# A change to a kernel

A Trainium2 kernel in Tile for eight cores. Each change is traced through the code before it is run; then its result is given, and at the end why.

## The inputs

From the reference program:

~~~python
D_MODEL = 1024
BATCH = 1
SEQ = 1024
DEPTH = 1
CHUNK = 64
Q_BLOCK = 128
HEAD_DIM = 64
MIX_WIDTH = D_MODEL
A_WIDTH = MIX_WIDTH // 2
B_WIDTH = MIX_WIDTH - A_WIDTH
A_HEADS = A_WIDTH // HEAD_DIM
B_HEADS = B_WIDTH // HEAD_DIM
KV_LATENT = 128
IDX_HEADS = 4
IDX_DIM = 32
TOPK_MAX = 256
NUM_BUCKETS = 32
MAX_DISTANCE = 128
ROPE_BASE = 10000.0
RMS_EPS = 1e-6
GN_EPS = 1e-5
FFN_HIDDEN = ((-(-(8 * D_MODEL) // 3) + 255) // 256) * 256
IN_SIZES = [A_WIDTH, KV_LATENT, IDX_HEADS * IDX_DIM, IDX_DIM, IDX_HEADS,
            B_WIDTH, B_WIDTH, B_WIDTH, B_WIDTH]
IN_WIDTH = sum(IN_SIZES)
IN_OFFSETS = [int(o) for o in np.cumsum(IN_SIZES)[:-1]]
kernel_name = "hybrid_dsa_retention_chunk_causal"
_drawn_inputs = setup_float32
def setup_float32(seed: int = 0) -> dict:
    key = jax.random.key(0)
    ks = jax.random.split(key, 20)
    f32 = jnp.float32
    def nrm(k, shape, fan_in):
        return jax.random.normal(k, shape, f32) * fan_in ** -0.5
    def gain(k, shape):
        return 1.0 + 0.02 * jax.random.normal(k, shape, f32)
    return {
        "x": jax.random.normal(ks[0], (BATCH, SEQ, D_MODEL), f32),
        "norm1_w": gain(ks[1], (DEPTH, D_MODEL)),
        "w_in": nrm(ks[2], (DEPTH, D_MODEL, IN_WIDTH), D_MODEL),
        "q_norm_w": gain(ks[3], (DEPTH, HEAD_DIM)),
        "k_norm_w": gain(ks[4], (DEPTH, HEAD_DIM)),
        "kv_norm_w": gain(ks[5], (DEPTH, KV_LATENT)),
        "w_uk": nrm(ks[6], (DEPTH, KV_LATENT, HEAD_DIM), KV_LATENT),
        "w_uv": nrm(ks[7], (DEPTH, KV_LATENT, HEAD_DIM), KV_LATENT),
        "rel_bias": 0.1 * jax.random.normal(ks[8], (NUM_BUCKETS, A_HEADS), f32),
        "ret_gn_w": gain(ks[9], (DEPTH, B_WIDTH)),
        "ret_gn_b": 0.02 * jax.random.normal(ks[10], (DEPTH, B_WIDTH), f32),
        "w_out": nrm(ks[11], (DEPTH, MIX_WIDTH, D_MODEL), MIX_WIDTH),
        "norm2_w": gain(ks[12], (DEPTH, D_MODEL)),
        "w_gate": nrm(ks[13], (DEPTH, D_MODEL, FFN_HIDDEN), D_MODEL),
        "w_up": nrm(ks[14], (DEPTH, D_MODEL, FFN_HIDDEN), D_MODEL),
        "w_down": nrm(ks[15], (DEPTH, FFN_HIDDEN, D_MODEL), FFN_HIDDEN),
    }
def setup_float32(seed=0):
    import zlib
    import numpy as np
    out = dict(_drawn_inputs(seed))
    spreads = {}
    factors = {'q_norm_w': 8.0,
     'k_norm_w': 8.0,
     'kv_norm_w': 8.0,
     'rel_bias': 8.0,
     'ret_gn_w': 31.586,
     'ret_gn_b': 29.857,
     'norm2_w': 13.065}
    for name, (base, spread) in spreads.items():
        noise = np.random.default_rng([zlib.crc32(name.encode()), seed]).standard_normal(out[name].shape)
        drawn = base * np.exp(spread * noise) if base else spread * noise
        out[name] = __import__('jax').numpy.asarray(drawn.astype(out[name].dtype))
    for name, factor in factors.items():
        out[name] = (out[name] * factor).astype(out[name].dtype)
    return out
def setup_inputs():
    return {k: jnp.asarray(v).astype(jnp.bfloat16) for k, v in setup_float32(0).items()}
~~~

## The kernel

This version passes the check below. Parts that the changes do not touch are left out, as marked.

~~~python
import numpy as np
import ml_dtypes
import concourse.bass as bass
import concourse.tile as tile
from concourse.masks import make_identity
from concourse import mybir
from concourse.libnrt import PhysicalAddress, get_dma_mask_from_physical, logical_to_physical_core_id
A = mybir.AluOpType
F = mybir.ActivationFunctionType
AX = mybir.AxisListType
f32 = mybir.dt.float32
bf16 = mybir.dt.bfloat16
RG = [list(range(8))]
EPS = 1e-6
GN_EPS = 1e-5
NEG = -1.0e30
BAD = -1.0e9
RAMP = 0.9e-24
NPASS = 9
NF = 2816
def input_shard_spec():
    return {"x": (None, ("core_a", "core_b", "hbm"), None)}
def _tables():
# ... lines 24 to 53 left out
    D = np.zeros((128, 8, 128))
    for h in range(8):
        D[:, h] = np.where(i[None] >= p[:, None], np.exp((i[None] - p[:, None]).clip(0) * lg[h]), 0) / 8.0
    QD = np.zeros((128, 4, 128))
# ... lines 58 to 71 left out
def _route(logical, phys, node):
    rank = logical % 8
    on = [logical_to_physical_core_id(logical - rank + r, node, trn_type="TRN2") for r in range(8)]
    assert on[rank] == phys
    masks = [get_dma_mask_from_physical(p, on[0]) for p in on]
    return rank, PhysicalAddress.from_phys(on[0], node_id=node), masks[rank], sum(bin(m).count("1") for m in masks[1:])
def kernel(tc, ins, outs):
    nc = tc.nc
    V, S, G, T, SP = nc.vector, nc.scalar, nc.gpsimd, nc.tensor, nc.sync
# ... lines 81 to 85 left out
    tb_d = nc.dram_tensor("t_bias", [8, 768], bf16, kind="Internal")
# ... lines 87 to 91 left out
    def bvec(name, n):
        ap = ins[name]
        return bass.AP(ap.tensor if hasattr(ap, "tensor") else ap, 0, [[0, 128], [1, n]])
    def dep(a, b, sync=True):
        tc.add_manual_dep(
            a.ins, b.ins.name,
            mybir.DependencyInfo(
                mybir.DependencyClass.Sync if sync else mybir.DependencyClass.NoSync,
                mybir.DependencyReason.DATA), reason="order")
    with tc.sbuf_pool(name="wbig", bufs=1) as WP, tc.sbuf_pool(name="per", bufs=1) as P, \
            tc.sbuf_pool(name="wk", bufs=2) as K, tc.psum_pool(name="ps", bufs=1) as PS:
        def pa(name):
            return PS.tile([128, 1024], f32, name=name, tag="A", bufs=2)
        def pb(name, shape, dt=f32):
            return PS.tile(shape, dt, name=name, tag="B", bufs=2)
        def pr_(name, shape, dt=f32):
            return PS.tile(shape, dt, name=name, tag="R", bufs=2)
        NT = [(0, 512), (512, 1024), (1024, 1536), (1536, 2048), (2048, 2560), (2560, 2816)]
        U0 = 45632
        O0 = U0 + 45056
        WIN = WP.tile([128, 8, 2852], bf16, name="WIN", offset=0)
        WOUT = WP.tile([128, 8, 1024], bf16, name="WOUT", offset=O0)
        WU = [WP.tile([128, 8, b - a], bf16, name="WU%d" % i, offset=U0 + i * 8192) for i, (a, b) in enumerate(NT)]
        WG = [WP.tile([128, 8, b - a], bf16, name="WG%d" % i, offset=i * 8192) for i, (a, b) in enumerate(NT)]
        WDA = [WP.tile([128, 16, 256], bf16, name="WDA%d" % c, offset=(c // 2) * 8192 + (U0 if c % 2 else 0)) for c in range(4)]
        WDB = [WP.tile([128, 6, 256], bf16, name="WDB%d" % c, offset=16384 + (c % 2) * 3072 + (U0 if c // 2 else 0)) for c in range(4)]
        LB = WP.tile([128, 8, 1024], bf16, name="LB", offset=U0 + 24576)
        RL = [WP.tile([128, 1024], f32, name="RL%d" % i, offset=U0 + 24576 + i * 4096) for i in range(4)]
        PC = [(0, 256), (256, 512), (512, 768), (768, 1024)]
        EVO = [WP.tile([128, 8, b - a], bf16, name="EVO%d" % i, offset=O0 + a * 16) for i, (a, b) in enumerate(PC)]
        with tc.manual_schedule(engines={mybir.EngineType.PE, mybir.EngineType.Activation, mybir.EngineType.DVE, mybir.EngineType.Pool}):
            def rsq(out, in0, add, tmp, n=1):
                V.tensor_scalar(out=tmp, in0=in0, scalar1=add, scalar2=None, op0=A.add)
                G.tensor_tensor(out=out, in0=tmp, in1=mh[:, 0:n], op=A.pow)
            last = [None]
            def ld(out, in_, gate=None):
                d = SP.dma_start(out=out, in_=in_)
                if last[0] is not None:
                    dep(d, last[0], False)
                if gate is not None:
                    dep(d, gate)
                last[0] = d
                return d
            def ldw(src, a, b, gate=None):
                return ld(WIN[:, :, a:b], src[:, :, a:b], gate)
            x = P.tile([128, 1024], bf16, name="x")
            ld(x[:], ins["x"][0])
            cb = P.tile([128, 1920], bf16, name="cb")
            cbi = P.tile([128, 128], bf16, name="cbi")
            make_identity(nc, cbi[:])
            vec = P.tile([8, 128], bf16, name="vec")
            vec2 = P.tile([9, 128], bf16, name="vec2")
# ... lines 144 to 148 left out
            wz = K.tile([128, 512], bf16, name="wz", tag="pe")
            V.memset(wz[:], 0.0)
            mh = P.tile([128, 8], f32, name="mh")
            V.memset(mh[:], -0.5)
            act0 = P.tile([128, 1], f32, name="act0")
            S.activation(out=act0[:], in_=mh[:, 0:1], func=F.Exp)
            wkv = P.tile([128, 128], bf16, name="wkv")
# ... lines 156 to 159 left out
            per = P.tile([128, 144], f32, name="per")
            ld(per[:], per_d[bass.ds(pid_sp * 128, 128), :])
            base = K.tile([128, 1024], f32, name="base", tag="sc")
            ld(base[:], base_d[bass.ds(pid_sp * 128, 128), :])
            knw = P.tile([128, 64], bf16, name="knw")
            ld(knw[:], bvec("k_norm_w", 64))
            rb = P.tile([32, 8], bf16, name="rb")
            ld(rb[:], ins["rel_bias"][:, :])
            oh = K.tile([32, 768], bf16, name="oh", tag="zf2")
            ld(oh[:], oh_d[:, :])
            qnw = P.tile([128, 64], bf16, name="qnw")
# ... lines 171 to 177 left out
            EVIK = P.tile([96, 15, 128], bf16, name="EVIK", tag="evik")
            EVK = P.tile([128, 15, 194], bf16, name="EVK", tag="evk")
            EVU = P.tile([128, 8, 256], bf16, name="EVU", tag="evu")
            ones = P.tile([128, 128], bf16, name="ones")
# ... lines 182 to 185 left out
            skv = P.tile([128, 194], bf16, name="skv")
            kaug = P.tile([128, 128], bf16, name="kaug")
            qaug = P.tile([128, 8, 128], bf16, name="qaug")
# ... lines 189 to 194 left out
            pid0 = P.tile([128, 1], f32, name="pid0")
            V.tensor_copy(out=pid0[:], in_=mh[:, bass.ds(pid_v, 1)])
            tt = P.tile([128, 2 * NPASS + 2], f32, name="tt")
            ab = P.tile([128, 2 * NPASS + 2], f32, name="ab")
            pm2 = P.tile([128, 2 * NPASS], f32, name="pm2")
# ... lines 200 to 206 left out
            junk = K.tile([128, 1024], bf16, name="junk", tag="junk", bufs=1)
            st = P.tile([128, 64], f32, name="st")
# ... lines 209 to 214 left out
            nv = P.tile([128, 8], f32, name="nv")
            V.tensor_copy(out=nv[:], in_=pvec[:])
            pxt = [PS.tile([128, 2, 128], bf16, name="pxt%d" % c, tag="BBAA"[c], bufs=2) for c in range(4)]
            for k in range(8):
                T.transpose(pxt[k // 2][:, k % 2, :], x[:, k * 128:(k + 1) * 128], ident)
            hi = [P.tile([128, 128], bf16, name="hi%d" % k) for k in range(8)]
            lo = [P.tile([128, 128], bf16, name="lo%d" % k) for k in range(8)]
# ... lines 222 to 232 left out
            def xs(k, both=True):
                return [hi[k][:], lo[k][:]] if both else [hi[k][:]]
# ... lines 235 to 250 left out
            nv2 = P.tile([128, 9], f32, name="nv2")
            S.copy(out=nv2[:], in_=pvec2[:])
            ikaug = P.tile([128, 96], bf16, name="ikaug")
            cth = P.tile([128, 2, 128], bf16, name="cth")
# ... lines 255 to 258 left out
            ziq = P.tile([128, 164], f32, name="ziq")
            S.copy(out=ziq[:], in_=zi[:])
            iqaug = P.tile([128, 4, 96], bf16, name="iqaug")
# ... lines 262 to 265 left out
            csq = P.tile([128, 128], bf16, name="csq")
            S.activation(out=csq[:], in_=pct[:], func=F.Square, scale=128.0 ** -0.5)
            pwf = pa("pwf")
            def warm(n):
                for i in range(n):
                    T.matmul(pwf[:, 0:512], lhsT=wz[:, 0:128], rhs=wz[:], start=True, stop=True)
# ... lines 272 to 275 left out
            sik = P.tile([96, 128], bf16, name="sik")
# ... lines 277 to 280 left out
            scr = P.tile([1, 2], f32, name="scr")
# ... lines 282 to 291 left out
            iqT = P.tile([96, 4, 128], bf16, name="iqT", tag="iqT")
# ... lines 293 to 297 left out
            def zmm(ps, a, b, both, ks=range(8)):
                for k in ks:
                    l = xs(k, both)
                    for i, src in enumerate(l):
                        T.matmul(ps, lhsT=src, rhs=WIN[:, k, a:b], start=(k == 0 and i == 0), stop=(k == 7 and i == len(l) - 1))
            zq = pr_("zq", [128, 512])[:]
            zmm(zq, 0, 512, True, range(0, 1))
            ikw = P.tile([96, 8, 128], bf16, name="ikw", tag="ikw")
            V.tensor_copy(out=ikw[:], in_=EVIK[:, bass.ds(pid_v, 8), :])
            iw = ziq[:, 160:164]
            iwp = P.tile([128, 8], f32, name="iwp")
            V.tensor_scalar(out=iwp[:, 0:4], in0=iw, scalar1=0.0, scalar2=None, op0=A.max)
            V.tensor_scalar(out=iwp[:, 4:8], in0=iw, scalar1=0.0, scalar2=None, op0=A.min)
            kq = P.tile([128, 64], f32, name="kq")
# ... lines 312 to 314 left out
            sT_ = K.tile([8, 768], bf16, name="sT_", tag="zf2")
            def bias_row(a):
                pt = pb("ptb", [8, 384])
                T.matmul(pt[:], lhsT=rb[:], rhs=oh[:, a:a + 384], start=True, stop=True)
                S.copy(out=sT_[:, a:a + 384], in_=pt[:])
            def mult(e, out, in0, in1):
                e.tensor_tensor(out=out, in0=in0, in1=in1, op=A.mult)
            kw = P.tile([128, 8, 128], bf16, name="kw")
            vw = P.tile([128, 8, 66], bf16, name="vw", tag="vw")
            kwf = kw[:].rearrange("p a b -> p (a b)")
            ikwf = ikw[:].rearrange("p a b -> p (a b)")
            ss = P.tile([128, 64], f32, name="ss")
            qs = P.tile([128, 24], f32, name="qs")
            qs2 = P.tile([128, 8], f32, name="qs2")
            junk2_ = P.tile([128, 256], bf16, name="junk2_")
            rh = P.tile([128, 1], f32, name="rh")
            cos = P.tile([128, 96], f32, name="cos")
# ... lines 332 to 336 left out
            def score_mm(h):
                pd = pa("pd")
                for c in range(2):
                    T.matmul(pd[:, c * 512:(c + 1) * 512], lhsT=iqT[:, h, :], rhs=ikwf[:, c * 512:(c + 1) * 512], start=True, stop=True)
                for c in (range(2) if h == 0 else range(1)):
                    cs = slice(c * 512, (c + 1) * 512) if h == 0 else slice(0, 1024)
                    S.activation(out=RL[h][:, cs], in_=pd[:, cs], func=F.Relu, accum_out=st[:, 16 + 4 * c + h:17 + 4 * c + h])
            def score_acc(h):
                s2t = K.tile([128, 1024], f32, name="s2t", tag="sc")
                for c in (range(2) if h == 0 else range(1)):
                    cs = slice(c * 512, (c + 1) * 512) if h == 0 else slice(0, 1024)
                    V.scalar_tensor_tensor(out=s2t[:, cs], in0=RL[h][:, cs], scalar=iw[:, h:h + 1], in1=scs[-1][:, cs], op0=A.mult, op1=A.add)
                scs.append(s2t)
# ... lines 350 to 357 left out
            score_acc(1)
            score_mm(3)
            zmm(zq, 0, 512, True, range(4, 5))
            bias_row(0)
            bias_row(384)
            pkt = pr_("pkt", [128, 128], bf16)
            T.transpose(pkt[:], kaug[:], ident)
            zmm(zq, 0, 512, True, range(5, 8))
            kbl = ldw(w_in, 1316, 1828, mark0)
            vbl = ldw(w_in, 1828, 2340, mark0)
            cbl = ld(cb[:], cb_d[:, :], kbl)
            ld(tb_d[:, :], sT_[:])
            qbl = ldw(w_in, 804, 1316, vbl)
            BQ = P.tile([128, 8, 256], bf16, name="BQ")
            BQl = ld(BQ[:], bass.AP(tb_d[:, :].tensor, 0, [[1, 128], [768, 8], [1, 256]]))
            gnw = P.tile([128, 512], bf16, name="gnw", tag="gnw")
            ld(gnw[:], bvec("ret_gn_w", 512))
            gnb = P.tile([128, 512], bf16, name="gnb", tag="gnb")
            ld(gnb[:], bvec("ret_gn_b", 512))
            gbl = ldw(w_in, 2340, 2852, cbl)
            score_acc(2)
            S.copy(out=skv[:, 0:128], in_=pkt[:])
            V.scalar_tensor_tensor(out=ss[:, 44:52].rearrange("p (c h) -> p c h", c=2), in0=st[:, 16:24].rearrange("p (c h) -> p c h", c=2), scalar=1.0,
                                   in1=iwp[:, 0:4].unsqueeze(1).to_broadcast([128, 2, 4]), op0=A.mult, op1=A.mult, accum_out=ss[:, 8:9])
            V.scalar_tensor_tensor(out=ss[:, 44:52].rearrange("p (c h) -> p c h", c=2), in0=st[:, 16:24].rearrange("p (c h) -> p c h", c=2), scalar=1.0,
                                   in1=iwp[:, 4:8].unsqueeze(1).to_broadcast([128, 2, 4]), op0=A.mult, op1=A.mult, accum_out=ss[:, 9:10])
            for o, pc, sc_, ad in ((10, 132, 8, per[:, 140:144]), (14, 136, 9, ss[:, 10:14])):
                mult(G, ss[:, 52:56], per[:, pc:pc + 4], ss[:, sc_:sc_ + 1].to_broadcast([128, 4]))
                G.tensor_tensor(out=ss[:, o:o + 4], in0=ss[:, 52:56], in1=ad, op=A.add)
            i1 = cc.remote_dma_broadcast_einops(EVK[:, 7:15, :], skv[:], remote_sem=s1_, repeat="R p f -> S p R f")
            trig1 = cc.last_trigger
            cc.wait_inc(s1_, i1, acquire=[EVK[:]])
            col1.__exit__(None, None, None)
            col2 = tc.collective(replica_groups=RG, shared_outs=[EVU[:]], sems=1)
            cc2 = col2.__enter__()
            for h in range(8):
                S.activation(out=junk2_[:, 0:64], in_=zq[:, h * 64:h * 64 + 64], func=F.Square, scale=0.125, accum_out=qs2[:, h:h + 1])
            zqf = K.tile([128, 512], f32, name="zqf", tag="zf")
            S.copy(out=zqf[:], in_=zq)
            prev = [qbl, gbl]
            def ldc(out, in_):
                prev.append(ld(out, in_, prev[-2]))
            for k in (0, 2, 4, 6):
                ldc(WOUT[:, k:k + 2, :], w_out[:, k:k + 2, :])
            ldc(WU[0][:, 0:4, :], w_u[:, 0:4, 0:512])
            ldc(WU[0][:, 4:8, :], w_u[:, 4:8, 0:512])
            score_acc(3)
            sc = scs[-1]
            ng, gk, wid, mid = (ss[:, 14 + i:15 + i] for i in range(4))
            invw, nmid, nmid1 = (ss[:, 18 + i:19 + i] for i in range(3))
            V.reciprocal(out=invw, in_=wid)
            u = K.tile([128, 1024], f32, name="u", tag="f4")
            V.tensor_scalar(out=u[:], in0=sc[:], scalar1=gk, scalar2=ng, op0=A.mult, op1=A.max)
            G.tensor_scalar(out=qs[:, 8:16], in0=qs2[:], scalar1=epsv, scalar2=None, op0=A.add)
            G.tensor_tensor(out=qs[:, 16:24], in0=qs[:, 8:16], in1=mh[:, 0:8], op=A.pow)
            pww = pa("pww")
            def warm2(n):
                for i in range(n):
                    T.matmul(pww[:, 0:512], lhsT=wz[:, 0:128], rhs=wz[:], start=True, stop=True)
            zk = pr_("zk", [128, 512])
            zmm(zk[:], 1316, 1828, False)
            zkf = K.tile([128, 512], f32, name="zkf", tag="zk")
            S.copy(out=zkf[:], in_=zk[:])
            S.copy(out=kw[:], in_=EVK[:, bass.ds(pid_a, 8), 0:128])
            zvt = pr_("zvt", [128, 4, 128])
            for j in range(4):
                for k in range(8):
                    T.matmul(zvt[:, j, :], lhsT=WIN[:, k, 1828 + j * 128:1956 + j * 128], rhs=xs(k, False)[0], start=(k == 0), stop=(k == 7))
            q1 = K.tile([128, 8, 64], f32, name="q1", tag="zf")
            mult(G, q1[:], zqf[:].rearrange("p (h d) -> p h d", h=8), qs[:, 16:24].unsqueeze(2).to_broadcast([128, 8, 64]))
            S.copy(out=qaug[:, :, 1:65], in_=q1[:])
            G.tensor_tensor(out=qaug[:, :, 65:128], in0=q1[:, :, 0:63], in1=qaug[:, :, 1:64], op=A.subtract)
            V.scalar_tensor_tensor(out=nmid, in0=mid, scalar=-1.0, in1=invw, op0=A.mult, op1=A.mult)
            sp = K.tile([128, 1024], f32, name="sp", tag="sc")
            V.scalar_tensor_tensor(out=sp[:], in0=u[:], scalar=0.0, in1=sc[:], op0=A.min, op1=A.add)
            V.tensor_scalar(out=nmid1, in0=nmid, scalar1=1.0, scalar2=None, op0=A.add)
            s16 = P.tile([128, 1024], bf16, name="s16", tag="s16")
            V.tensor_scalar(out=s16[:], in0=sp[:], scalar1=invw, scalar2=nmid, op0=A.mult, op1=A.add)
            nsp = K.tile([128, 1024], f32, name="nsp", tag="f4")
            def rot(zsrc, dst, e):
                zz = zsrc.rearrange("p (h t d) -> p h t d", h=8, t=2)
                t1 = K.tile([128, 512], f32, name="t1", tag="zf2")
                t2 = K.tile([128, 512], f32, name="t2", tag="zf2")
                mult(e, t1[:].rearrange("p (a d) -> p a d", d=32), zsrc.rearrange("p (a d) -> p a d", d=32),
                     cos[:, 0:32].unsqueeze(1).to_broadcast([128, 16, 32]))
                mult(e, t2[:].rearrange("p (h t d) -> p h t d", h=8, t=2), zz[:, :, ::-1, :],
                     cos[:, 32:96].rearrange("p (t d) -> p t d", t=2).unsqueeze(1).to_broadcast([128, 8, 2, 32]))
                e.tensor_tensor(out=dst, in0=t1[:], in1=t2[:], op=A.add)
            def raw(h):
                pl = pa("pl")
                for c in range(2):
                    T.matmul(pl[:, c * 512:(c + 1) * 512], lhsT=qT[h][:], rhs=kwf[:, c * 512:(c + 1) * 512], start=True, stop=(c == 0))
                T.matmul(pl[:, 768:1024], lhsT=flip, rhs=BQ[:, h, :], start=False, stop=True)
                if h == 7:
                    return pl
                S.copy(out=LB[:, h, :], in_=pl[:])
            zvb = P.tile([128, 4, 128], bf16, name="zvb", tag="qdT")
            S.copy(out=zvb[:], in_=zvt[:])
            warm2(6)
            pvr = pr_("pvr", [128, 512])
            for j in range(4):
                T.matmul(pvr[:, j * 128:(j + 1) * 128], lhsT=zvb[:, j, :], rhs=Ct, start=True, stop=True)
            vr = P.tile([128, 512], bf16, name="vr", tag="vr")
            S.activation(out=vr[:], in_=pvr[:], func=F.Copy, scale=rstd)
            qT = [P.tile([128, 128], bf16, name="qT%d" % i, tag="qT%d" % i) for i in range(8)]
            zqb = pr_("zqb", [128, 512])
            zmm(zqb[:], 804, 1316, False, range(0, 2))
            pqt = pb("pqt", [128, 8, 128], bf16)
            for h in range(8):
                T.transpose(pqt[:, h, :], qaug[:, h, :], ident)
            zmm(zqb[:], 804, 1316, False, range(2, 4))
            for i in range(8):
                S.copy(out=qT[i][:], in_=pqt[:, i, :])
            krb = P.tile([128, 512], bf16, name="krb", tag="krb")
            rot(zkf[:], krb[:], G)
            kdec = P.tile([128, 512], bf16, name="kdec", tag="kdec")
            mult(G, kdec[:].rearrange("p (h d) -> p h d", h=8), krb[:].rearrange("p (h d) -> p h d", h=8),
                 per[:, 100:108].unsqueeze(2).to_broadcast([128, 8, 64]))
            G.tensor_copy(out=vw[:], in_=EVK[:, bass.ds(pid_g, 8), 128:194])
            raw(0)
            raw(1)
            S.activation(out=nsp[:], in_=sp[:], func=F.Identity, scale=invw, bias=nmid1)
            raw(2)
            zmm(zqb[:], 804, 1316, False, range(4, 8))
            zqbf = K.tile([128, 512], f32, name="zqbf", tag="zk")
            S.copy(out=zqbf[:], in_=zqb[:])
            ob = P.tile([128, 512], bf16, name="ob", tag="ob")
            qrb = P.tile([128, 512], bf16, name="qrb", tag="qrb")
            rot(zqbf[:], qrb[:], G)
            raw(3)
            pu = pr_("pu", [128, 4, 128])
            for pr in range(4):
                T.matmul(pu[:, pr, :], lhsT=kdec[:, pr * 128:(pr + 1) * 128], rhs=vr[:, pr * 128:(pr + 1) * 128], start=True, stop=True)
            su = P.tile([128, 4, 64], bf16, name="su")
            S.copy(out=su[0:64], in_=pu[0:64, :, 0:64])
            S.copy(out=su[64:128], in_=pu[64:128, :, 64:128])
            i2 = cc2.remote_dma_broadcast_einops(EVU[:], su[:].rearrange("p a b -> p (a b)"), remote_sem=cc2.sems[0], repeat="R p f -> S p R f")
            trig2 = cc2.last_trigger
            cc2.wait_inc(cc2.sems[0], i2, acquire=[EVU[:]])
            col2.__exit__(None, None, None)
            raw(4)
            zg = pr_("zg", [128, 512])
            zmm(zg[:], 2340, 2852, False, range(0, 4))
            raw(5)
            zmm(zg[:], 2340, 2852, False, range(4, 6))
            raw(6)
            zmm(zg[:], 2340, 2852, False, range(6, 8))
            for i in (1, 2):
                ld(WU[i][:], w_u[:, :, NT[i][0]:NT[i][1]])
            for i in (0, 1, 2, 3, 4):
                ld(WG[i][:], w_g[:, :, NT[i][0]:NT[i][1]])
            mjunk = P.tile([128, 1024], bf16, name="mjunk", tag="mjunk")
            for k in range(NPASS):
                t = tt[:, k - 1:k] if k else 0.0
                c = st[:, 32 + k:33 + k]
                V.tensor_scalar(out=mjunk[:], in0=s16[:], scalar1=t, scalar2=-255.5, op0=A.is_ge, op1=A.add, accum_out=c)
                if k:
                    pair = ab[:, 2 * k:2 * k + 2]
                    V.tensor_tensor(out=pair, in0=pm2[:, 2 * k:2 * k + 2], in1=t.to_broadcast([128, 2]), op=A.add)
                else:
                    pair = pm2[:, 0:2]
                V.scalar_tensor_tensor(out=tt[:, k:k + 1], in0=c, scalar=pair[:, 0:1], in1=pair[:, 1:2], op0=A.min, op1=A.max)
            cc_ = st[:, 32:32 + NPASS]
            hi_t = tt[:, NPASS - 1:NPASS]
            pen = ss[:, 24:24 + NPASS]
            V.tensor_scalar(out=pen, in0=cc_, scalar1=0.0, scalar2=-2000.0, op0=A.is_ge, op1=A.mult)
            ms = K.tile([128, 1024], f32, name="ms", tag="sc")
            V.scalar_tensor_tensor(out=ms[:], in0=s16[:], scalar=hi_t, in1=nsp[:], op0=A.is_lt, op1=A.mult)
            V.tensor_tensor_reduce(out=ss[:, 36:36 + NPASS], in0=cc_, in1=pen, scale=1.0, scalar=-6.5, op0=A.add, op1=A.max, accum_out=ss[:, 22:23])
            mx8 = P.tile([128, 8], f32, name="mx8")
            V.max(out=mx8[:], in_=ms[:])
            oj = P.tile([128, 8], f32, name="oj")
            V.scalar_tensor_tensor(out=oj[:], in0=per[:, 124:132], scalar=ss[:, 22:23], in1=mx8[:], op0=A.is_equal, op1=A.mult, accum_out=ss[:, 23:24])
            mneg = P.tile([128, 1024], bf16, name="mneg")
            V.tensor_scalar(out=mneg[:], in0=nsp[:], scalar1=ss[:, 23:24], scalar2=NEG, op0=A.is_le, op1=A.mult)
            oa = P.tile([128, 512], bf16, name="oa")
            nmx = P.tile([128, 135], bf16, name="nmx")
            G.memset(nmx[:, 8:135], 0.0)
            gs = P.tile([128, 40], f32, name="gs")
            pes, pos = [], []
            def rowmax(h):
                lj = K.tile([128, 1024], bf16, name="lj", tag="junk", bufs=1)
                V.tensor_tensor_reduce(out=lj[:], in0=LB[:, h, :], in1=mneg[:], scale=1.0, scalar=-3.0e38, op0=A.add, op1=A.max, accum_out=st[:, 48 + h:49 + h])
                V.tensor_scalar(out=nmx[:, 7 - h:8 - h], in0=st[:, 48 + h:49 + h], scalar1=-1.0, scalar2=None, op0=A.mult)
            def rowset(h):
                if h % 4 == 0:
                    pos.append(pb("po", [128, 512]))
                pm = pos[-1][:, 384:512]
                T.matmul(pm, lhsT=nmx[:, 7 - h:135 - h], rhs=ident, start=True, stop=True)
                S.copy(out=qT[h][0:1, :], in_=pm[0:1, :])
            def pov(g):
                return pos[g][:, 0:260].rearrange("p (h d) -> p h d", h=4)
            pps = []
            def lmm(h, then=None, at=3, pre=False):
                pp = pa("pp")
                if pre:
                    for s in range(8):
                        ps = pp[:, s * 128:(s + 1) * 128]
                        T.matmul(ps, lhsT=mneg[:, s * 128:(s + 1) * 128], rhs=ident, start=(s % 4 == 0), stop=False)
                        if s >= 6:
                            T.matmul(ps, lhsT=BQ[:, h, (s - 6) * 128:(s - 5) * 128], rhs=flip, start=False, stop=False)
                    rowset(h)
                for s in range(8):
                    ps = pp[:, s * 128:(s + 1) * 128]
                    if not pre:
                        T.matmul(ps, lhsT=mneg[:, s * 128:(s + 1) * 128], rhs=ident, start=True, stop=False)
                        if s >= 6:
                            T.matmul(ps, lhsT=BQ[:, h, (s - 6) * 128:(s - 5) * 128], rhs=flip, start=False, stop=False)
                    T.matmul(ps, lhsT=kw[:, s, :], rhs=qT[h][:], start=False, stop=(not pre or s % 4 == 3))
                    if s == at and then is not None:
                        rowset(then)
                pps.append(pp)
            def lexp(h):
                pe = K.tile([128, 8, 128], bf16, name="pe", tag="pe")
                S.activation(out=pe[:].rearrange("p a b -> p (a b)"), in_=pps[h][:], func=F.Exp)
                pes.append(pe)
            def pv(h):
                po = pov(h // 4)
                for s in range(8):
                    T.matmul(po[:, h % 4, :], lhsT=pes[h][:, s, :], rhs=vw[:, s, 0:65], start=(s == 0), stop=(s == 7))
            def norm_o(g, a, b):
                po = pov(g)
                n = b - a
                rc = K.tile([128, 4], f32, name="rc", tag="rc")
                V.reciprocal(out=rc[:, 0:n], in_=po[:, a:b, 64])
                V.tensor_tensor(out=oa[:, g * 256 + a * 64:g * 256 + b * 64].rearrange("p (h d) -> p h d", h=n), in0=po[:, a:b, 0:64],
                                in1=rc[:, 0:n].unsqueeze(2).to_broadcast([128, n, 64]), op=A.mult)
            sttz = P.tile([128, 4, 2, 64], bf16, name="sttz", tag="mjunk")
            G.memset(sttz[:], 0.0)
            swu = P.tile([128, 7, 4, 64], bf16, name="swu", tag="evik")
            mult(G, swu[:], EVU[:, 0:7, :].rearrange("p r (a e) -> p r a e", a=4),
                 per[:, 68:96].rearrange("p (r a) -> p r a", r=7).unsqueeze(3).to_broadcast([128, 7, 4, 64]))
            ST = P.tile([128, 16, 128], bf16, name="ST", tag="evk")
            sTf, sTr = ST[:, 0:8, :], ST[:, 8:16, :]
            prss = []
            def ret_mm(i):
                prs = pr_("prs%d" % i, [128, 4, 128])
                for pr in range(4):
                    sl = slice(64 * i, 64 * i + 64)
                    T.matmul(prs[:, pr, :], lhsT=kqT[sl, pr, :], rhs=kqT[sl, 4 + pr, :], start=True, stop=True)
                prss.append(prs)
            def ret_cp(i):
                S.copy(out=sTf.rearrange("p (a b) c -> p a b c", b=2)[:, :, i, :], in_=prss[i][:])
            def ret_decay(i):
                v = [a.rearrange("p (a b) c -> p a b c", b=2)[:, :, i, :] for a in (sTr, sTf, Dt.rearrange("p (a c) -> p a c", c=128))]
                mult(G, *v)
            rowmax(0)
            rowmax(1)
            rowmax(2)
            rowmax(3)
            rowmax(4)
            stf = K.tile([128, 256], f32, name="stf", tag="rt2")
            V.tensor_reduce(out=stf[:], in_=swu[:].rearrange("p r a e -> p (a e) r"), axis=AX.X, op=A.add)
            for i in range(2):
                sl = slice(64 * i, 64 * i + 64)
                V.tensor_copy(out=sttz[sl, :, i, :], in_=stf[sl, :].rearrange("p (a e) -> p a e", a=4))
            rowmax(5)
            rowmax(6)
            ptk = pb("ptk", [128, 8, 128], bf16)
            for pr in range(4):
                T.transpose(ptk[:, pr, :], krb[:, pr * 128:(pr + 1) * 128], ident)
                T.transpose(ptk[:, 4 + pr, :], qrb[:, pr * 128:(pr + 1) * 128], ident)
            kqT = P.tile([128, 8, 128], bf16, name="kqT", tag="ikw")
            S.copy(out=kqT[:, 0:4, :], in_=ptk[:, 0:4, :])
            S.copy(out=kqT[:, 4:8, :], in_=ptk[:, 4:8, :])
            pl7 = raw(7)
            qdT = P.tile([128, 4, 128], bf16, name="qdT", tag="qdT")
            mult(G, qdT[:], kqT[:, 4:8, :], QDt.rearrange("p (a b) -> p a b", a=4))
            lmm(0, None, 3, True)
            S.copy(out=LB[:, 7, :], in_=pl7[:])
            rowset(1)
            lexp(0)
            ret_mm(0)
            ret_cp(0)
            ret_decay(0)
            lmm(1, 2)
            lexp(1)
            pv(0)
            ret_mm(1)
            ret_cp(1)
            ret_decay(1)
            th = K.tile([128, 512], f32, name="th", tag="zf2")
            S.activation(out=th[:], in_=zg[:], func=F.Tanh, scale=rh[:])
            lmm(2, 3)
            lexp(2)
            zgh = K.tile([128, 512], f32, name="zgh", tag="zf2")
            S.activation(out=zgh[:], in_=zg[:], func=F.Copy, scale=rh[:])
            sg = K.tile([128, 512], f32, name="sg", tag="zk")
            mult(G, sg[:], th[:], zgh[:])
            sg2 = K.tile([128, 512], f32, name="sg2", tag="zk")
            G.tensor_tensor(out=sg2[:], in0=sg[:], in1=zgh[:], op=A.add)
            pv(1)
            lmm(3, 4)
            lexp(3)
            pv(2)
            ysq = K.tile([128, 8, 64], f32, name="ysq", tag="zf")
            pys = pr_("py", [128, 8, 64])
            for pr in range(4):
                T.matmul(pys[:, 2 * pr:2 * pr + 2, :], lhsT=qdT[:, pr, :], rhs=sttz[:, pr, :, :], start=True, stop=False)
                for hh in (2 * pr, 2 * pr + 1):
                    T.matmul(pys[:, hh, :], lhsT=sTr[:, hh, :], rhs=vr[:, hh * 64:(hh + 1) * 64], start=False, stop=(hh % 2 == 1))
            S.activation(out=ysq[:], in_=pys[:], func=F.Square, scale=0.125)
            V.tensor_reduce(out=gs[:, 16:24], in_=ysq[:], axis=AX.X, op=A.add)
            sgw = K.tile([128, 512], f32, name="sgw", tag="zf2")
            mult(G, sgw[:], sg2[:], gnw[:])
            rsq(gs[:, 32:40], gs[:, 16:24], GN_EPS, gs[:, 24:32], 8)
            rowmax(7)
            lmm(4, 5)
            lexp(4)
            pv(3)
            norm_o(0, 0, 4)
            ysg = K.tile([128, 512], f32, name="ysg", tag="zf")
            mult(V, ysg[:], pys[:].rearrange("p a b -> p (a b)"), sgw[:])
            sgb = K.tile([128, 512], f32, name="sgb", tag="zf2")
            mult(G, sgb[:], sg2[:], gnb[:])
            oT = [P.tile([128, 4, 128], bf16, name="oT%d" % c, tag="oT%d" % c) for c in range(2)]
            def o_tr(pt, src, c, k0, n, e):
                for k in range(n):
                    T.transpose(pt[:, k, :], src[:, (k0 + k) * 128:(k0 + k + 1) * 128], ident)
                e(out=oT[c][:, k0:k0 + n, :], in_=pt)
            def pot(name):
                return PS.tile([128, 16, 128], bf16, name=name, tag="A", bufs=2)
            lmm(5, 6)
            lexp(5)
            pv(4)
            y2 = K.tile([128, 512], f32, name="y2", tag="zf")
            mult(V, y2[:].rearrange("p (a b) -> p a b", a=8), ysg[:].rearrange("p (a b) -> p a b", a=8),
                 gs[:, 32:40].unsqueeze(2).to_broadcast([128, 8, 64]))
            V.tensor_tensor(out=ob[:], in0=y2[:], in1=sgb[:], op=A.add)
            lmm(6, 7, 6)
            o_tr(pr_("pot0", [128, 2, 128], bf16)[:], oa, 0, 0, 2, S.copy)
            lexp(6)
            pv(5)
            norm_o(1, 0, 2)
            px = [pb("px0", [128, 512]), pr_("px1", [128, 512])]
            def pxm(c, kk, last=False):
                for k in kk:
                    T.matmul(px[c][:], lhsT=oT[k // 4][:, k % 4, :], rhs=WOUT[:, k, c * 512:(c + 1) * 512],
                             start=(k == 0), stop=(last and k == kk[-1]))
            lmm(7)
            lexp(7)
            for c in range(2):
                pxm(c, (0, 1))
            pt = pot("pot1")
            for k in range(4):
                T.transpose(pt[:, k, :], ob[:, k * 128:(k + 1) * 128], ident)
            T.transpose(pt[:, 8, :], oa[:, 256:384], ident)
            V.tensor_copy(out=oT[1][:], in_=pt[:, 0:4, :])
            V.tensor_copy(out=oT[0][:, 2, :], in_=pt[:, 8, :])
            pv(6)
            pv(7)
            norm_o(1, 2, 4)
            pxm(0, (4, 5, 6, 7, 2))
            o_tr(pot("pot2")[:, 0:1, :], oa, 0, 3, 1, V.tensor_copy)
            pxm(1, (4, 5))
            pxm(0, (3,), True)
            x2 = K.tile([128, 1024], f32, name="x2", tag="sc")
            x2b = P.tile([128, 1024], bf16, name="x2b", tag="s16")
            hT = [P.tile([128, 4, 128], bf16, name="hT%d" % c, tag=("gnb", "vw")[c]) for c in range(2)]
            px2 = [PS.tile([128, 2, 128], bf16, name="px2%d" % q, tag="ABAR"[q], bufs=2) for q in range(4)]
            def x2_copy(q):
                V.tensor_tensor(out=x2b[:, q * 256:(q + 1) * 256], in0=px[q // 2][:, (q % 2) * 256:(q % 2 + 1) * 256],
                                in1=x[:, q * 256:(q + 1) * 256], op=A.add)
            def x2_tr(q):
                for k in (2 * q, 2 * q + 1):
                    T.transpose(px2[q][:, k % 2, :], x2b[:, k * 128:(k + 1) * 128], ident)
                if q == 3:
                    V.tensor_tensor(out=hT[q // 2][:, 2 * (q % 2):2 * (q % 2) + 2, :], in0=px2[q][:],
                                    in1=nv2[:, 2 * q:2 * q + 2].unsqueeze(2).to_broadcast([128, 2, 128]), op=A.mult)
                else:
                    for k in (2 * q, 2 * q + 1):
                        S.activation(out=hT[k // 4][:, k % 4, :], in_=px2[q][:, k % 2, :], func=F.Copy, scale=nv2[:, k:k + 1])
            x2_copy(0)
            x2_copy(1)
            pxm(1, (6, 7, 2))
            x2_tr(0)
            pxm(1, (3,), True)
            x2_tr(1)
            x2_copy(2)
            x2_copy(3)
            x2_tr(2)
            x2_tr(3)
            for i in (3, 4):
                ld(WU[i][:], w_u[:, :, NT[i][0]:NT[i][1]])
            ld(WG[5][:], w_g[:, :, NT[5][0]:NT[5][1]])
            ld(WU[5][:], w_u[:, :, NT[5][0]:NT[5][1]])
            col3 = tc.collective(replica_groups=RG, shared_outs=[e[:] for e in EVO], sems=len(PC))
            cc = col3.__enter__()
            junk2 = K.tile([128, 1024], bf16, name="junk2", tag="junk", bufs=1)
            S.activation(out=junk2[:], in_=x2b[:], func=F.Square, scale=1.0 / 32, accum_out=st[:, 9:10])
            rstd2 = st[:, 11:12]
            rsq(rstd2, st[:, 9:10], EPS, st[:, 15:16])
            for c in range(2):
                V.tensor_tensor(out=x2[:, c * 512:(c + 1) * 512], in0=px[c][:], in1=x[:, c * 512:(c + 1) * 512], op=A.add)
            aT = [P.tile([128, 4, 128], bf16, name="aT%d" % i, tag=("krb", "kdec", "vr", "qdT", "iqT", "gnw")[i]) for i in range(6)]
            for i, (a, b) in enumerate(NT):
                n = b - a
                nb = n // 128
                pg, pup = (PS.tile([128, 4, 128], f32, name=nm, tag=tg if i else "A", bufs=2) for nm, tg in (("pg", "B"), ("pup", "R")))
                for ps, w in ((pg, WG), (pup, WU)):
                    for j in range(nb):
                        for k in range(8):
                            T.matmul(ps[:, j, :], lhsT=w[i][:, k, j * 128:(j + 1) * 128], rhs=hT[k // 4][:, k % 4, :], start=(k == 0), stop=(k == 7))
                if i == 0:
                    dg = K.tile([128, 2, 128], bf16, name="dg", tag="rt1")
                    V.tensor_scalar(out=dg[:, 0, :], in0=ident, scalar1=rstd2, scalar2=None, op0=A.mult)
                    V.scalar_tensor_tensor(out=dg[:, 1, :], in0=ident, scalar=rstd2, in1=dg[:, 0, :], op0=A.mult, op1=A.subtract)
                    pR = PS.tile([128, 128], f32, name="pR", tag="B", bufs=2)
                    for j in range(2):
                        T.matmul(pR[:], lhsT=ones[:], rhs=dg[:, j, :], start=(j == 0), stop=(j == 1))
                    R = P.tile([128, 128], f32, name="R")
                    V.tensor_copy(out=R[:], in_=pR[:])
                Rb = R[:].unsqueeze(1).to_broadcast([128, nb, 128])
                g1 = K.tile([128, 4, 128], f32, name="g1", tag="zf")
                V.tensor_tensor(out=g1[:, 0:nb, :], in0=pg[:, 0:nb, :], in1=Rb, op=A.mult)
                sl_ = K.tile([128, 4, 128], f32, name="sl_", tag="zf2")
                S.activation(out=sl_[:, 0:nb, :], in_=g1[:, 0:nb, :], func=F.Silu)
                slr = K.tile([128, 4, 128], f32, name="slr", tag="zk")
                G.tensor_tensor(out=slr[:, 0:nb, :], in0=sl_[:, 0:nb, :], in1=Rb, op=A.mult)
                V.tensor_tensor(out=aT[i][:, 0:nb, :], in0=pup[:, 0:nb, :], in1=slr[:, 0:nb, :], op=A.mult)
            for c, (a, b) in enumerate(PC):
                ld(WDA[c][:], w_d[:, 0:16, a:b])
                if c < 3:
                    ld(WDB[c][:], w_d[:, 16:22, a:b])
            fin = [P.tile([128, b - a], bf16, name="fin%d" % i, tag=("ob", "fin1", "fin2", "fin3")[i]) for i, (a, b) in enumerate(PC)]
            pf = [PS.tile([128, b - a], f32, name="pf%d" % i, tag=("A", "A", "B", "R")[i], bufs=2) for i, (a, b) in enumerate(PC)]
            for i, (a, b) in enumerate(PC):
                for k in range(22):
                    T.matmul(pf[i][:], lhsT=aT[k // 4][:, k % 4, :], rhs=(WDA[i][:, k, :] if k < 16 else WDB[i][:, k - 16, :]), start=(k == 0), stop=(k == 21))
                f_i = V.tensor_tensor(out=fin[i][:], in0=pf[i][:], in1=x2[:, a:b], op=A.add)
                if i == 0:
                    ld(WDB[3][:], w_d[:, 16:22, PC[3][0]:PC[3][1]], f_i)
            ov = outs[0][0].rearrange("(r p) f -> p r f", p=128)
            for arm in tc.SwitchCoreId([mybir.EngineType.Pool, mybir.EngineType.SP], n=256):
                rank, dst, mask, total = _route(arm.logical, arm.pa.phys, arm.node_id_4)
                if rank == 0:
                    cc.wait_entry_barrier(synchronizes=[EVO[0][:]])
                for i, (a, b) in enumerate(PC):
                    if rank:
                        cc.remote_dma(EVO[i][:, rank, :], fin[i][:], remote_sem=cc.sems[i], pid=dst.pnc, routing_id=dst.rid,
                                      dma_engine_mask=mask)
                    else:
                        cc.wait_inc(cc.sems[i], total, acquire=[EVO[i][:]])
                        SP.dma_start(out=ov[:, 0, a:b], in_=fin[i][:])
                        SP.dma_start(out=ov[:, 1:8, a:b], in_=EVO[i][:, 1:8, :])
            col3.__exit__(None, None, None)
~~~

## The check

Each version is built for the chip and then run in the instruction-level simulator with its race detector on. The run must end, and the outputs must be finite and agree with the reference within bounds. A version can fail by a data race, a semaphore race, a deadlock, NaN or inf, wrong values, a read of memory that it has not written, or a refusal by the build. The simulator fills memory that was never written with NaN and refuses most reads of bytes that still belong to an earlier tile. Tile gives a tile its slot at its first write; tiles of one tag take their slots in the order in which the code first writes them, while other ready work may be reordered; a deadlock over slots is found when the kernel is built.

## Change 1, to the kernel above

~~~diff
--- before.py
+++ after.py
@@ -556,7 +556,6 @@
                         T.matmul(ps, lhsT=mneg[:, s * 128:(s + 1) * 128], rhs=ident, start=(s % 4 == 0), stop=False)
                         if s >= 6:
                             T.matmul(ps, lhsT=BQ[:, h, (s - 6) * 128:(s - 5) * 128], rhs=flip, start=False, stop=False)
-                    rowset(h)
                 for s in range(8):
                     ps = pp[:, s * 128:(s + 1) * 128]
                     if not pre:
@@ -606,21 +605,23 @@
             rowmax(2)
             rowmax(3)
             rowmax(4)
+            rowmax(5)
             stf = K.tile([128, 256], f32, name="stf", tag="rt2")
             V.tensor_reduce(out=stf[:], in_=swu[:].rearrange("p r a e -> p (a e) r"), axis=AX.X, op=A.add)
             for i in range(2):
                 sl = slice(64 * i, 64 * i + 64)
                 V.tensor_copy(out=sttz[sl, :, i, :], in_=stf[sl, :].rearrange("p (a e) -> p a e", a=4))
-            rowmax(5)
             rowmax(6)
+            rowmax(7)
             ptk = pb("ptk", [128, 8, 128], bf16)
             for pr in range(4):
                 T.transpose(ptk[:, pr, :], krb[:, pr * 128:(pr + 1) * 128], ident)
                 T.transpose(ptk[:, 4 + pr, :], qrb[:, pr * 128:(pr + 1) * 128], ident)
             kqT = P.tile([128, 8, 128], bf16, name="kqT", tag="ikw")
             S.copy(out=kqT[:, 0:4, :], in_=ptk[:, 0:4, :])
+            pl7 = raw(7)
+            rowset(0)
             S.copy(out=kqT[:, 4:8, :], in_=ptk[:, 4:8, :])
-            pl7 = raw(7)
             qdT = P.tile([128, 4, 128], bf16, name="qdT", tag="qdT")
             mult(G, qdT[:], kqT[:, 4:8, :], QDt.rearrange("p (a b) -> p a b", a=4))
             lmm(0, None, 3, True)
@@ -650,6 +651,8 @@
             lmm(3, 4)
             lexp(3)
             pv(2)
+            lmm(4, 5)
+            lexp(4)
             ysq = K.tile([128, 8, 64], f32, name="ysq", tag="zf")
             pys = pr_("py", [128, 8, 64])
             for pr in range(4):
@@ -661,9 +664,6 @@
             sgw = K.tile([128, 512], f32, name="sgw", tag="zf2")
             mult(G, sgw[:], sg2[:], gnw[:])
             rsq(gs[:, 32:40], gs[:, 16:24], GN_EPS, gs[:, 24:32], 8)
-            rowmax(7)
-            lmm(4, 5)
-            lexp(4)
             pv(3)
             norm_o(0, 0, 4)
             ysg = K.tile([128, 512], f32, name="ysg", tag="zf")
~~~

### Trace

1. The hunks, in order.
   - `lmm` with `pre` loses `rowset(h)`; this concerns tag B tile `po`, `nmx` and `qT[0]` row 0.
   - `rowmax(5)` moves above `stf`. `rowmax(7)` comes to stand right after `rowmax(6)`; it reads `LB[:, 7, :]` and `mneg`, and writes `lj`, `st[:, 55]` and `nmx[:, 0]`.
   - `raw(7)` (tag A) moves above the second `kqT` copy, with `rowset(0)` after it.
   - `lmm(4, 5)` and `lexp(4)` move above the `ysq`/`pys` block; this touches tags A and pe, and `pos[1]`.
   - The old `rowmax(7)`, `lmm(4, 5)` and `lexp(4)` go from their former place.

2. `rowset(0)`. Does it still precede its reader? `lmm(0, None, 3, True)` reads `qT[0]` only in `T.matmul(ps, lhsT=kw[:, s, :], rhs=qT[h][:], ...)`, and `rowset(0)` is now coded earlier still. `raw(0)`, which needed `qT[0]` before row 0 is overwritten, is also earlier. The weights `nmx[:, 7:135]` are column 7 from `rowmax(0)` and columns 8..134 from `G.memset`. All are written.

3. Tag B, two slots: `ptk` is first written before `po`, in both versions. `po` takes the slot of `pqt`, whose readers are the `qT` copies far above. The second `po`, opened by `rowset(4)` in `lmm(3, 4)`, takes the slot of `ptk`, whose last reader is the copy to `kqT[:, 4:8, :]`. That copy now follows the copy of `rowset(0)` on ScalarE, and neither waits on the other in a circle. Closed.

4. `raw(7)` earlier: `pl7` takes an A slot after `raw(6)`'s turn, with `raw(5)`'s `pl` released by its `S.copy`. `pp` of `lmm(0)` takes the other slot. `lmm(1)` needs `pl7` back, released by `S.copy(out=LB[:, 7, :], in_=pl7[:])`, which stands right after `lmm(0)`. That copy waits only on PE work and on earlier accesses to `LB`. No cycle.

5. `lmm(4, 5)` earlier: `pp` for head 4 takes the slot of `pps[2]`, freed by `lexp(2)`. `rowset(5)` inside needs `nmx` column 2 from `rowmax(5)`, coded above. `lexp(4)` writes the third-back slot of `pe`, that of `pes[2]`, last read by `pv(2)`, which precedes it. `pes[3]` stays in the other slot for `pv(3)`. `lmm(5, 6)` takes the slot of `pps[3]`, read by `lexp(3)`. Closed.

6. `rowmax` order. Trips 0, 1, ..., 6 read `LB[:, h, :]`, each written by `S.copy(out=LB[:, h, :], in_=pl[:])` in `raw(h)`, all coded before `mneg`. `rowmax(5)` above `stf` is fed by `raw(5)`; `lj` has one slot and one engine. Closed.

7. `rowmax(7)`. Who writes `LB[:, 7, :]` before it? `raw(7)` leaves early: `if h == 7: return pl`. The only writer is `S.copy(out=LB[:, 7, :], in_=pl7[:])`, after `lmm(0, None, 3, True)`. In code order that copy now comes after `rowmax(7)`; formerly it came before. Tile derives dependencies from recorded accesses in code order, so the copy waits for the DVE read rather than the reverse. No later line repairs it, and DVE keeps the manual order.

8. What do those bytes hold? `LB` starts at U0 + 24576 and row 7 covers bytes 14336..16383 of it. `RL[3]` starts at the same base plus 12288 and is 4096 bytes long, so row 7 is the upper half of `RL[3]`, written by `score_mm(3)` as fp32. `LB` has taken the range over through `raw(0)`, but no `LB` write has reached row 7. The read therefore meets bytes of an earlier tile, which the simulator refuses.

9. Downstream, if the read were let through, fp32 halves read as bf16 would set the row maximum for head 7, and `nmx[:, 0]` would feed `rowset(7)` with a false shift. That is a second consequence of the same fault, met later than the read.

10. Weighing: the slot moves of steps 3 to 5 close. The fault of step 7 is present on every schedule, as a read before the write in code order, and it is not a race, because the later copy is ordered behind the read. The forecast is a refused read of bytes still belonging to `RL[3]`, at `rowmax(7)`.

Verdict before the run: it reads memory that it has not written, or goes out of bounds (chance of passing: 3 in 100).

### Result

The version read memory that it had not written, or went out of bounds.

~~~text
concourse.bass_interp.WorkerFailure: Worker process crashed during simulation: 1 (exit code 1), 2 (exit code 1), 3 (exit code 1), 4 (exit code 1), 5 (exit code 1), 6 (exit code 1), 7 (exit code 1), 8 (exit code 1)
Worker 1 raised RuntimeError: Attempt to read data for sbuf tensor LB_128 (id: 28) accessed memory that's potentially conflicting with
- RL3_132 (line 119, id: 32)
(The other workers' errors are in this exception's `raised`, and on stderr.)
~~~

## Trying a fix

Steps 7 and 8 found this fault. The message's LB_128 is `LB`, read at row 7 by the early `rowmax(7)`; RL3_132 is `RL[3]`, whose upper half still holds those bytes. The repair moves that call behind `S.copy(out=LB[:, 7, :], in_=pl7[:])`.

~~~diff
--- before.py
+++ after.py
@@ -613,5 +613,4 @@
                 V.tensor_copy(out=sttz[sl, :, i, :], in_=stf[sl, :].rearrange("p (a e) -> p a e", a=4))
             rowmax(6)
-            rowmax(7)
             ptk = pb("ptk", [128, 8, 128], bf16)
             for pr in range(4):
@@ -627,4 +626,5 @@
             lmm(0, None, 3, True)
             S.copy(out=LB[:, 7, :], in_=pl7[:])
+            rowmax(7)
             rowset(1)
             lexp(0)
~~~

VectorE now reads row 7 only after ScalarE has written it, and `nmx[:, 0]` is still ready before `rowset(7)`. The copy waits for `raw(7)`, not for this read, so no circle forms. No tile or byte is added. The first fault may have hidden one in the earlier `rowset(0)` or `lmm(4, 5)`, but their two-slot turns in tags A, B and pe close on recount. A pass is likely. Chance of passing: 92 in 100.

The patched version passed the check.

The run confirms the misplaced `rowmax(7)` as the fault and the rest of the change as sound in the simulator; the patched version was not run on a chip. The patch cures the fault by putting the read behind its writer. It gives up having row 7's maximum taken before `lmm(0, None, 3, True)`. The former place, after the `rsq` of `gs[:, 32:40]`, would also put it behind the copy.

## Why change 1 failed

Tile takes dependencies from the recorded accesses in code order, so a read gets only the writers coded before it; a writer coded later is ordered behind the read. Before the change, `rowmax(7)` stood after the `rsq` of `gs[:, 32:40]`, below row 7's copy.

A chip would be harmed: by the code's order, head 7's maximum would come from stale bytes read as bf16, and `rowset(7)` would put that wrong shift into `qT[7]` (not run).

The trace in hindsight. The forecast was right. Step 7 decided it, and step 8's offsets recount correctly.

Step 5 is false: "writes the third-back slot of `pe`, that of `pes[2]`". Tag `pe` has two slots, so `pes[4]` takes the slot two back; the tile named, `pes[2]`, and its last reader `pv(2)` are right.

The patched version keeps the earlier `raw(7)`, `rowset(0)` and `lmm(4, 5)`, so its pass supports the orderings of steps 2 to 5 in the simulator.

To carry over. When a read is moved earlier in the code, find the writer of every part that it reads and keep the read below each of them: a special case such as `if h == 7: return pl` can leave one row written much later than the rest.
